# A change to a kernel

A Trainium2 kernel in Tile. Each change is traced through the code before it is run; then its result is given, and at the end why.

## The inputs

From the reference program:

~~~python
D_MODEL = 1024
BATCH = 1
SEQ = 512
DEPTH = 2
MIX_WIDTH = D_MODEL
CONV_WIDTH = MIX_WIDTH // 2
ATT_WIDTH = MIX_WIDTH - CONV_WIDTH
HEAD_DIM = 64
N_ATT_HEADS = ATT_WIDTH // HEAD_DIM
N_CONV_GROUPS = CONV_WIDTH // HEAD_DIM
CONV_K = 3
N_MEM = 256
N_XHEADS = 4
XHEAD_DIM = D_MODEL // N_XHEADS
D_FF = 2816
Q_BLOCK = 128
EPS = 1e-6
IN_COLS = 3 * CONV_WIDTH + 3 * ATT_WIDTH + N_ATT_HEADS
SPLITS = [CONV_WIDTH, 2 * CONV_WIDTH, 3 * CONV_WIDTH,
          3 * CONV_WIDTH + ATT_WIDTH, 3 * CONV_WIDTH + 2 * ATT_WIDTH,
          3 * CONV_WIDTH + 3 * ATT_WIDTH]
kernel_name = "hybrid_conv_fox_macaron_memxattn"
_drawn_inputs = setup_inputs
def setup_inputs(seed: int = 0) -> dict:
    key = jax.random.key(seed)
    ks = jax.random.split(key, 24)
    f32 = jnp.float32
    def w(k, shape, fan_in):
        return jax.random.normal(k, shape, f32) * (fan_in ** -0.5)
    def gain(k, shape):
        return 1.0 + 0.1 * jax.random.normal(k, shape, f32)
    return {
        "x": jax.random.normal(ks[0], (BATCH, SEQ, D_MODEL), f32),
        "mem": jax.random.normal(ks[1], (BATCH, N_MEM, D_MODEL), f32),
        "g_ffn1": gain(ks[2], (DEPTH, D_MODEL)),
        "w_ffn1_gu": w(ks[3], (DEPTH, D_MODEL, 2 * D_FF), D_MODEL),
        "w_ffn1_down": w(ks[4], (DEPTH, D_FF, D_MODEL), D_FF),
        "g_mix": gain(ks[5], (DEPTH, D_MODEL)),
        "w_mix_in": w(ks[6], (DEPTH, D_MODEL, IN_COLS), D_MODEL),
        "w_conv": w(ks[7], (DEPTH, CONV_K, CONV_WIDTH), CONV_K),
        "b_f": 2.0 + 0.5 * jax.random.normal(ks[8], (DEPTH, N_ATT_HEADS), f32),
        "g_conv_out": gain(ks[9], (DEPTH, CONV_WIDTH)),
        "g_att_out": gain(ks[10], (DEPTH, ATT_WIDTH)),
        "w_mix_out": w(ks[11], (DEPTH, MIX_WIDTH, D_MODEL), MIX_WIDTH),
        "g_xattn": gain(ks[12], (DEPTH, D_MODEL)),
        "g_mem": gain(ks[13], (DEPTH, D_MODEL)),
        "w_xq": w(ks[14], (DEPTH, D_MODEL, D_MODEL), D_MODEL),
        "w_xkv": w(ks[15], (DEPTH, D_MODEL, 2 * D_MODEL), D_MODEL),
        "w_xo": w(ks[16], (DEPTH, D_MODEL, D_MODEL), D_MODEL),
        "g_ffn2": gain(ks[17], (DEPTH, D_MODEL)),
        "w_ffn2_gu": w(ks[18], (DEPTH, D_MODEL, 2 * D_FF), D_MODEL),
        "w_ffn2_down": w(ks[19], (DEPTH, D_FF, D_MODEL), D_FF),
        "g_final": gain(ks[20], (D_MODEL,)),
    }
def setup_inputs(seed=0):
    import zlib
    import numpy as np
    out = dict(_drawn_inputs(seed))
    spreads = {}
    factors = {'g_xattn': 5.229, 'g_mem': 3.328}
    for name, (base, spread) in spreads.items():
        noise = np.random.default_rng([zlib.crc32(name.encode()), seed]).standard_normal(out[name].shape)
        drawn = base * np.exp(spread * noise) if base else spread * noise
        out[name] = __import__('jax').numpy.asarray(drawn.astype(out[name].dtype))
    for name, factor in factors.items():
        out[name] = (out[name] * factor).astype(out[name].dtype)
    return out
~~~

## The kernel

This version passes the check below. Parts that the changes do not touch are left out, as marked.

~~~python
from contextlib import ExitStack
import concourse.bass as bass
import concourse.tile as tile
from concourse import mybir
from concourse._compat import with_exitstack
F32 = mybir.dt.float32
F32R = mybir.dt.float32r
AF = mybir.ActivationFunctionType
ALU = mybir.AluOpType
AX = mybir.AxisListType
PSUM = bass.MemoryType.PSUM
P = 128
D = 1024
S = 512
NM = 256
DEPTH = 2
DFF = 2816
KD = D // P
CW = 512
NT = S // P
NH = 8
NXH = 4
EPS = 1e-6
CHUNKS = (256, 512, 512, 512, 512, 512)
C_ID, C_ONE, C_MASK, C_COEF = 0, 128, 256, 768
N_COEF = 12
N_CONST = C_COEF + N_COEF
BIG_BUFS = 12
UNIT_BUFS = 3
AHEAD = 2
T_BUFS = 56
class Weights:
    def __init__(self, nc, big_pool, unit_pool):
        self.nc, self.big_pool, self.unit_pool = nc, big_pool, unit_pool
        self.raws, self.units, self.limits = [], [], []
        self.loaded = self.freed = self.split = self.taken = 0
        self.tiles, self.ready = {}, {}
        self.limit, self.slow = 0, 0
    def big(self, shape, dt=F32):
        return self.big_pool.tile(
            list(shape), dt, name="big", tag="big", padded_shape=[P, 1024 // shape[2] , shape[2]]
        )
    def raw(self, w, k0, nk, *cols):
        limit = self.limit
        if self.slow:
            self.slow -= 1
            limit = min(limit, self.limits[-1])
        self.limits.append(limit)
        self.raws.append((w, k0, nk, cols))
        return len(self.raws) - 1
    def unit(self, r, pre=None, after=None):
        self.units.append((r, pre, after or (lambda: self.free(r))))
    def block(self, w, k0, nk, *cols):
        self.unit(self.raw(w, k0, nk, *cols))
    def quads(self, w, c0, n):
        r, tmp = {}, {}
        def raw(q, h):
            r[q, h] = self.raw(w, 2 * h + (4 if q[0] == "2" else 0), 2, (c0 + (DFF if q[1] == "2" else 0), n))
        def tt(out, a, b, op):
            self.nc.vector.tensor_tensor(out=out, in0=a, in1=b, op=op)
            return out
        def block(q, h):
            return self.tiles[r[q, h]]
        def keep():
            pass
        def t3(h):
            tmp[h] = self.big((P, 2, n))
            return tt(tmp[h], block("22", h), block("12", h), ALU.subtract)
        def t2(h):
            return tt(tmp[h], tmp[h], block("11", h), ALU.add)
        def t1(h):
            return tt(block("11", h), block("12", h), block("11", h), ALU.subtract)
        def t4(h):
            return tt(block("21", h), block("21", h), tmp.pop(h), ALU.subtract)
        def freeing(*qs):
            return lambda: [self.free(r[q]) for q in qs]
        def product(i):
            for h in range(2):
                if i == 1:
                    raw("11", h)
                    self.unit(r["11", h], None, keep)
                elif i == 7:
                    raw("22", h)
                    raw("12", h)
                    self.unit(None, lambda h=h: t3(h), keep)
                elif i == 2:
                    raw("21", h)
                    self.unit(r["21", h], None, keep)
                elif i == 6:
                    self.unit(None, lambda h=h: t2(h), keep)
                elif i == 5:
                    self.unit(None, lambda h=h: t1(h), freeing(("11", h), ("12", h)))
                elif i == 4:
                    self.unit(None, lambda h=h: t4(h), freeing(("21", h)))
                else:
                    self.unit(r["22", h], None, freeing(("22", h)))
        return product
    def free(self, r):
        del self.tiles[r]
        self.freed += 1
        self.load()
    def load(self, most=None):
        while self.loaded < len(self.raws) and self.loaded - self.freed < self.limits[self.loaded]:
            if most is not None and self.loaded >= most:
                break
            w, k0, nk, cols = self.raws[self.loaded]
            t = self.big((P, nk, sum(n for _, n in cols)))
            at = 0
            for c0, n in cols:
                self.nc.sync.dma_start(
                    out=t[:, :, at : at + n],
                    in_=w[k0 * P : (k0 + nk) * P, c0 : c0 + n].rearrange("(k p) c -> p k c", p=P),
                )
                at += n
            self.tiles[self.loaded] = t
            self.loaded += 1
    def prefetch(self, n=AHEAD):
        while self.split < len(self.units) and self.split < self.taken + n:
            r, pre, after = self.units[self.split]
            src = pre() if pre else self.tiles[r]
            hi, lo = (
                self.unit_pool.tile(list(src.shape), F32R, name=e, tag=e, padded_shape=[P, 1024 // src.shape[2], src.shape[2]])
                for e in ("whi", "wlo")
            )
            self.nc.scalar.copy(out=hi, in_=src)
            self.nc.vector.tensor_tensor(out=lo, in0=src, in1=hi.bitcast(F32), op=ALU.subtract)
            self.ready[self.split] = (hi, lo)
            self.split += 1
            after()
    def take(self):
        self.prefetch(1)
        u = self.ready.pop(self.taken)
        self.taken += 1
        self.prefetch()
        return u
@with_exitstack
def trunk(ctx, tc, a, consts, out):
    nc = tc.nc
    cpool = ctx.enter_context(tc.tile_pool(name="cpool", bufs=1))
    big_pool = ctx.enter_context(tc.tile_pool(name="big", bufs=BIG_BUFS))
    unit_pool = ctx.enter_context(tc.tile_pool(name="unit", bufs=UNIT_BUFS))
    tpool = ctx.enter_context(tc.tile_pool(name="t", bufs=T_BUFS))
    spool = ctx.enter_context(tc.tile_pool(name="small", bufs=8))
    pspool = ctx.enter_context(tc.tile_pool(name="ps", bufs=8, space=PSUM))
    def T(dt=F32, shape=(P, 512)):
        return tpool.tile(list(shape), dt, name="t", tag="t")
    def SM(n):
        return spool.tile([P, n], F32, name="s", tag="s", padded_shape=[P, 8])
    def PS():
        return pspool.tile([P, 512], F32, name="ps", tag="ps")
    mm = nc.tensor.matmul
    def mm3(ps, lhs, rhs, first, last):
        pairs = ((lhs[0], rhs[0]), (lhs[0], rhs[1]), (lhs[1], rhs[0]))
        for i, (x, y) in enumerate(pairs):
            mm(ps, x, y, start=first and i == 0, stop=last and i == 2)
    def split(src, shape=(P, 512), n=None):
        hi, lo = T(F32R, shape), T(F32R, shape)
        h, l = (hi, lo) if n is None else (hi[:, :n], lo[:, :n])
        nc.scalar.copy(out=h, in_=src)
        nc.vector.tensor_tensor(out=l, in0=src, in1=h.bitcast(F32), op=ALU.subtract)
        return hi, lo
    def split_scaled(src, col, shape=(P, 512), hi=None, lo=None):
        if hi is None:
            hi, lo = T(F32R, shape), T(F32R, shape)
        nc.scalar.activation(out=hi, in_=src, func=AF.Copy, scale=col)
        nc.vector.scalar_tensor_tensor(
            out=lo, in0=src, scalar=col, in1=hi.bitcast(F32), op0=ALU.mult, op1=ALU.subtract
        )
        return hi, lo
    cst = cpool.tile([P, N_CONST], F32, name="cst")
    nc.sync.dma_start(out=cst[:, :C_MASK], in_=consts[:, :C_MASK])
    ident = cst[:, C_ID : C_ID + P]
    ones = cst[:, C_ONE : C_ONE + P]
    def coef(i, n=1):
        return cst[:, C_COEF + i : C_COEF + i + n]
    names = ("g_ffn1", "g_mix", "g_xattn", "g_mem", "g_ffn2")
    grow = cpool.tile([P, P], F32, name="grow")
    gcol = cpool.tile([P, P], F32, name="gcol")
    grow1 = cpool.tile([16, P], F32, name="grow1")
    nc.scalar.dma_start(out=grow1, in_=a["g_ffn1"].rearrange("l (j p) -> (l j) p", p=P))
    bf_row = cpool.tile([1, DEPTH * NH], F32, name="bf_row")
    def load_small():
        for i, n in enumerate(names):
            if i:
                nc.scalar.dma_start(
                    out=grow[16 * i : 16 * i + 16, :], in_=a[n].rearrange("l (j p) -> (l j) p", p=P)
                )
        nc.scalar.dma_start(out=grow[80:88, :], in_=a["g_final"].rearrange("(j p) -> j p", p=P))
        nc.scalar.dma_start(
            out=grow[88:96, :], in_=a["g_conv_out"].rearrange("l (j p) -> (l j) p", p=P)
        )
        nc.scalar.dma_start(
            out=grow[96:104, :], in_=a["g_att_out"].rearrange("l (j p) -> (l j) p", p=P)
        )
        nc.scalar.dma_start(
            out=grow[104:128, :], in_=a["w_conv"].rearrange("l k (j p) -> (l k j) p", p=P)
        )
        nc.scalar.dma_start(out=bf_row, in_=a["b_f"].rearrange("(o l) h -> o (l h)", o=1))
        nc.scalar.dma_start(out=cst[:, C_MASK:], in_=consts[:, C_MASK:])
    xin = {}
    def load_x(h):
        for u in range(2):
            both = big_pool.tile([P, 2, 512], F32, name="big", tag="big")
            nc.sync.dma_start(
                out=both,
                in_=a["x"][0, u * 256 : (u + 1) * 256, h * 512 : (h + 1) * 512].rearrange(
                    "(t p) c -> p t c", p=P
                ),
            )
            for t in range(2):
                xin[2 * u + t, h] = both[:, t, :]
    load_x(0)
    W = Weights(nc, big_pool, unit_pool)
    for l in range(DEPTH):
        for which in (1, 2):
            gu, dn = a[f"w_ffn{which}_gu"][l], a[f"w_ffn{which}_down"][l]
            if which == 2:
                w_in, w_out = a["w_mix_in"][l], a["w_mix_out"][l]
                W.limit = 4
                for k in range(4):
                    W.block(w_in, 2 * k, 2, (2560, 512))
# ... lines 222 to 227 left out
                for c in range(2):
                    for k in range(4):
                        W.block(a["w_xkv"][l], 2 * k, 2, (D + 512 * c, 512))
                W.limit = BIG_BUFS - 4
                for n in ("w_xq", "w_xo"):
                    for c in range(KD):
                        W.block(a[n][l], 0, KD, (P * c, P))
                W.slow = 10
            W.limit = BIG_BUFS - 2
            product = {}
            for op, c, i in ffn_plan():
                c0 = sum(CHUNKS[:c])
                if op == "plain":
                    W.block(gu, 2 * i, 2, (c0, 256), (DFF + c0, 256))
                elif op == "product":
                    if c not in product:
                        product[c] = W.quads(gu, c0, CHUNKS[c])
                    product[c](i)
                elif op == "down":
                    W.block(dn, c0 // P, CHUNKS[c] // P, (256 * i, 256))
    W.load(2)
    load_x(1)
    W.load()
    gps = PS()
    nc.tensor.transpose(gps[:, :16], grow1, ident[:16, :16])
    nc.vector.tensor_copy(out=gcol[:, :16], in_=gps[:, :16])
    def small():
        ps = PS()
        nc.tensor.transpose(ps[:, :P], grow, ident)
        nc.vector.tensor_copy(out=gcol[:, 16:], in_=ps[:, 16:P])
        for l in range(DEPTH):
            for q in range(8):
                nc.vector.tensor_copy(
                    out=bf_rep[:, l, q], in_=bf_v[:, l, :].unsqueeze(2).broadcast_to([1, NH, 2])
                )
        for l in range(DEPTH):
            mm(
                ps[:, P + l : P + l + 1], bf_rep[:, l].rearrange("o q h d -> o (q h d)"),
                ones[0:1, 0:1], start=True, stop=True,
            )
        nc.vector.tensor_copy(out=bf_col, in_=ps[:, P : P + DEPTH])
    def gain(n, l, j):
        return gcol[:, 16 * names.index(n) + 8 * l + j :][:, :1]
    def col(i):
        return gcol[:, i : i + 1]
    bf_rep = cpool.tile([1, DEPTH, 8, NH, 2], F32, name="bf_rep")
    bf_v = bf_row.rearrange("o (l h) -> o l h", l=DEPTH)
    bf_col = cpool.tile([P, DEPTH], F32, name="bf_col")
    mhalf = cpool.tile([P, NT], F32, name="mhalf")
    nc.vector.memset(mhalf, -0.5)
    class Norm:
        def __init__(self, width):
            self.width, self.acc = width, None
        def add(self, src):
            sq = T()
            nc.scalar.activation(out=sq, in_=src, func=AF.Square)
            if self.acc is None:
                self.acc = sq
            else:
                nc.vector.tensor_add(out=self.acc, in0=self.acc, in1=sq)
        def column(self):
            ps = PS()
            for t in range(NT):
                nc.tensor.transpose(
                    ps[:, t * P : (t + 1) * P], self.acc[:, t * P : (t + 1) * P], ident
                )
            v = SM(NT)
            nc.vector.tensor_reduce(
                out=v, in_=ps.rearrange("p (t f) -> p t f", t=NT), axis=AX.X, op=ALU.add
            )
            nc.vector.tensor_scalar(
                out=v, in0=v, scalar1=1.0 / self.width, scalar2=EPS, op0=ALU.mult, op1=ALU.add
            )
            self.r = SM(NT)
            nc.gpsimd.tensor_tensor(out=self.r, in0=v, in1=mhalf, op=ALU.pow)
            self.acc = None
        def spread(self):
            ps = PS()
            for t in range(NT):
                nc.tensor.transpose(
                    ps[:, t * P : (t + 1) * P], self.r[:, t : t + 1].broadcast_to([P, P]), ident
                )
            self.rb = T()
            nc.scalar.copy(out=self.rb, in_=ps)
    class Normed:
        def __init__(self, g):
            self.g, self.norm, self.h = g, Norm(D), [None] * KD
        def add(self, j):
            self.h[j] = split_scaled(x[j], self.g(j))
            self.norm.add(x[j])
    def normed(n, l):
        return Normed(lambda j: gain(n, l, j))
    def project(ps, w, h, c0=0, ks=None, nk=KD, first=None, last=None, n=512):
        ks = range(nk) if ks is None else ks
        for k in ks:
            mm3(
                ps[:, :n], [u[:, k, c0 : c0 + P] for u in w], [u[:, :n] for u in h[k]],
                first=(k == 0) if first is None else first and k == ks[0],
                last=(k == nk - 1) if last is None else last and k == ks[-1],
            )
    class FfnNormed:
        def __init__(self, g):
            self.g, self.norm = g, Norm(D)
            self.f, self.h, self.s, self.made = {}, {}, {}, {}
        def add(self, j):
            f = self.f[j] = T()
            nc.scalar.activation(out=f, in_=x[j], func=AF.Copy, scale=self.g(j))
            self.h[j] = split(f)
            self.norm.add(x[j])
        def part(self, i, k):
            if i in (1, 2, 4):
                half = slice(256, 512) if i == 4 else slice(0, 256)
                return [e[:, half] for e in self.h[k if i == 1 else k + 4]]
            return [e[:, k % 2, :] for e in self.made[i, k // 2]]
        def prepare(self, i):
            for k in range(4):
                a, b = self.f[k], self.f.get(k + 4)
                if i == 7:
                    s = self.s[k] = T()
                    o = s[:, :256]
                    nc.vector.tensor_sub(out=o, in0=a[:, :256], in1=a[:, 256:])
                elif i == 6:
                    s = self.s[k]
                    o = s[:, 256:]
                    nc.vector.tensor_add(out=s[:, :256], in0=a[:, 256:], in1=b[:, 256:])
                    nc.vector.tensor_sub(out=o, in0=s[:, :256], in1=a[:, :256])
                elif i == 5:
                    o = self.s[k][:, :256]
                else:
                    o = self.s.pop(k)[:, 256:]
                    nc.vector.tensor_sub(out=o, in0=b[:, :256], in1=o)
                    del self.f[k], self.f[k + 4]
                if k % 2 == 0:
                    self.made[i, k // 2] = T(F32R, (P, 2, 256)), T(F32R, (P, 2, 256))
                hi, lo = self.part(i, k)
                nc.scalar.copy(out=hi, in_=o)
                nc.vector.tensor_tensor(out=lo, in0=o, in1=hi.bitcast(F32), op=ALU.subtract)
    def ffn_normed(n, l):
        return FfnNormed(lambda j: gain(n, l, j))
    def swiglu_half(n, after, early=None):
        s, act, turned, banks = {}, {}, {}, []
        def product(c, i):
            m = CHUNKS[c]
            bank = [PS()[:, :m] for _ in range(2)]
            for h in range(2):
                w = W.take()
                for k in range(2):
                    for e in range(2):
                        mm3(
                            bank[e], [z[:, e * P : (e + 1) * P] for z in n.part(i, 2 * h + k)],
                            [z[:, k, :] for z in w], h == k == 0, h == k == 1,
                        )
            if c == 1 and i == 1:
                n.prepare(3)
            r = n.norm.r
            for e in range(2):
                ps = bank[e]
                if i in (1, 7):
                    s[i, e] = T()[:, :m]
                    nc.scalar.copy(out=s[i, e], in_=ps)
                elif i == 2:
                    act[c, e] = g = T()[:, :m]
                    nc.vector.tensor_add(out=g, in0=ps, in1=s[1, e])
                    nc.scalar.activation(out=g, in_=g, func=AF.Silu, scale=r[:, e : e + 1])
                elif i == 6:
                    v = s[1, e]
                    nc.vector.tensor_add(out=v, in0=ps, in1=v)
                    nc.vector.tensor_add(out=s[7, e], in0=v, in1=s[7, e])
                elif i == 5:
                    s[5, e] = T()[:, :m]
                    nc.vector.tensor_add(out=s[5, e], in0=ps, in1=s[7, e])
                    nc.vector.tensor_add(out=s[1, e], in0=ps, in1=s[1, e])
                elif i == 4:
                    act[c, 2 + e] = g = s.pop((7, e))
                    nc.vector.tensor_add(out=g, in0=ps, in1=g)
                    nc.scalar.activation(out=g, in_=g, func=AF.Silu, scale=r[:, 2 + e : 3 + e])
                    nc.vector.scalar_tensor_tensor(
                        out=g, in0=s.pop((5, e)), scalar=r[:, 2 + e : 3 + e], in1=g,
                        op0=ALU.mult, op1=ALU.mult,
                    )
                else:
                    v, g = s.pop((1, e)), act[c, e]
                    nc.vector.tensor_add(out=v, in0=ps, in1=v)
                    nc.vector.scalar_tensor_tensor(
                        out=g, in0=v, scalar=r[:, e : e + 1], in1=g, op0=ALU.mult, op1=ALU.mult
                    )
        def plain(i):
            if not i:
                banks.extend(PS() for _ in range(NT))
            w = W.take()
            if early and i == 1:
                early()
            for k in range(2):
                for t in range(NT):
                    mm3(
                        banks[t], [z[:, t * P : (t + 1) * P] for z in n.h[2 * i + k]],
                        [z[:, k, :] for z in w], i == k == 0, i == 3 and k == 1,
                    )
            if i == 2:
                n.norm.column()
            if i:
                n.prepare({1: 7, 2: 6, 3: 5}[i])
            if i == 3:
                r = n.norm.r
                for t in range(NT):
                    act[0, t] = g = T()[:, :256]
                    nc.scalar.activation(out=g, in_=banks[t][:, :256], func=AF.Silu, scale=r[:, t : t + 1])
                    nc.vector.scalar_tensor_tensor(
                        out=g, in0=banks[t][:, 256:], scalar=r[:, t : t + 1], in1=g,
                        op0=ALU.mult, op1=ALU.mult,
                    )
                banks.clear()
        def turn(c):
            g = [act.pop((c, t)) for t in range(NT)]
            turned[c] = []
            for f in range(CHUNKS[c] // P):
                ps = PS()
                for t in range(NT):
                    nc.tensor.transpose(ps[:, t * P : (t + 1) * P], g[t][:, f * P : (f + 1) * P], ident)
                turned[c].append(split(ps))
        def down(c, i):
            nk = CHUNKS[c] // P
            w = W.take()
            for e in range(2):
                j = 2 * i + e
                ps = PS()
                project(ps, w, turned[c], c0=e * P, nk=nk)
                nc.vector.scalar_tensor_tensor(
                    out=x[j], in0=ps, scalar=0.5, in1=x[j], op0=ALU.mult, op1=ALU.add
                )
                if c == len(CHUNKS) - 1:
                    after.add(j)
            if i == 3:
                del turned[c]
        for op, c, i in ffn_plan():
            if op == "plain":
                plain(i)
            elif op == "product":
                product(c, i)
            elif op == "turn":
                turn(c)
                if early and c == 2:
                    small()
            else:
                down(c, i)
        n.h.clear()
        n.made.clear()
    class Conv:
        def __init__(self, l, n):
            self.l, self.n, self.norm, self.y = l, n, Norm(CW), []
            self.rb2 = T()
            nc.scalar.activation(out=self.rb2, in_=n.norm.rb, func=AF.Square)
        def step(self, kind, i):
            ps = PS()
            project(ps, W.take(), self.n.h)
            t = T()
            if kind == "zc":
# ... lines 485 to 487 left out
            if kind == "zb":
                nc.vector.tensor_mul(out=t, in0=ps, in1=self.n.norm.rb)
                nc.vector.tensor_mul(out=t, in0=t, in1=self.u)
                self.norm.add(t)
                self.y.append(t)
                return
            nc.vector.tensor_mul(out=t, in0=ps, in1=self.c)
            self.u = o = T()
            tap = [col(104 + 12 * self.l + 4 * k + i) for k in range(3)]
            nc.scalar.activation(out=o, in_=t, func=AF.Copy, scale=tap[2])
            for s, w in ((1, tap[1]), (2, tap[0])):
                nc.vector.scalar_tensor_tensor(
                    out=o[:, s:], in0=t[:, : 512 - s], scalar=w, in1=o[:, s:], op0=ALU.mult, op1=ALU.add
                )
    def scaled(y, norm, base):
        for i, t in enumerate(y):
            nc.vector.scalar_tensor_tensor(
                out=t, in0=t, scalar=col(base + i), in1=norm.rb, op0=ALU.mult, op1=ALU.mult
            )
            yield split(t)
    def forget_bias(l, n, ps, q):
        z, ab = T(), T()
        nc.vector.tensor_mul(out=z, in0=ps, in1=n.norm.rb)
        bf = bf_col[:, l : l + 1]
        nc.vector.tensor_scalar(out=z, in0=z, scalar1=bf, scalar2=None, op0=ALU.add)
        nc.vector.scalar_tensor_tensor(out=ab, in0=z, scalar=-1.0, in1=z, op0=ALU.mult, op1=ALU.min)
        nc.vector.tensor_scalar(out=z, in0=z, scalar1=0.0, scalar2=None, op0=ALU.min)
        nc.scalar.activation(out=ab, in_=ab, func=AF.Exp)
        nc.scalar.activation(out=ab, in_=ab, func=AF.Ln, bias=1.0)
        nc.vector.tensor_sub(out=z, in0=z, in1=ab)
        c = T()
        nc.vector.memset(ab, 1.0)
        nc.vector.tensor_tensor_scan(out=c, data0=ab, data1=z, initial=0.0, op0=ALU.mult, op1=ALU.add)
        hi = T(F32R)
        nc.scalar.copy(out=hi, in_=c)
# ... lines 523 to 536 left out
    def by_size(a, b, c):
        return [a[:, :P], b[:, : 2 * P], a[:, P:], c]
    def pair():
        both = W.big((P, 2, 512), F32R)
        return both[:, 0, :], both[:, 1, :]
    def mixer(l, n, after):
        wf_raw = spool.tile([P, KD, NH], F32, name="wf_raw", tag="wf_raw", bufs=1)
# ... lines 544 to 557 left out
        wf2 = spool.tile([P, KD, NH, 2], F32, name="wf2", tag="wf2", bufs=1)
        nc.vector.tensor_copy(out=wf2, in_=wf_raw.unsqueeze(3).broadcast_to([P, KD, NH, 2]))
        wf = [unit_pool.tile([P, KD, P], F32R, name=f"w{e}", tag=f"w{e}") for e in ("hi", "lo")]
        rep = wf2.rearrange("p k h d -> p k (h d)").unsqueeze(2).broadcast_to([P, KD, 8, 16])
        w4 = [e.rearrange("p k (q c) -> p k q c", q=8) for e in wf]
        nc.scalar.copy(out=w4[0], in_=rep)
# ... lines 564 to 579 left out
        norm = Norm(CW)
# ... lines 581 to 610 left out
        def scores(h):
# ... lines 612 to 632 left out
            wsm[h] = w
        def turn(h):
            w = wsm.pop(h)
            his, los, pss = ([f() for _ in range(3)] for f in (lambda: T(F32R), lambda: T(F32R), PS))
            for kt, ps in enumerate(by_size(*pss)[::-1]):
                for t in range(kt, NT):
                    nc.tensor.transpose(
                        ps[:, (t - kt) * P : (t - kt + 1) * P],
                        w[t][:, kt * P : (kt + 1) * P], ident,
                    )
            for i, m in ((2, 512), (1, 256), (0, 512)):
                hi, lo, ps = his[i][:, :m], los[i][:, :m], pss[i][:, :m]
                nc.scalar.copy(out=hi, in_=ps)
                nc.vector.tensor_tensor(out=lo, in0=ps, in1=hi.bitcast(F32), op=ALU.subtract)
            wt[h] = list(zip(by_size(*his)[::-1], by_size(*los)[::-1]))
# ... lines 648 to 665 left out
        def job(n):
            for _ in range(n):
                kind, i = jobs.pop(0)
                (head_rows if kind in "qk" else conv.step)(kind, i)
# ... lines 670 to 703 left out
    def memory_load():
        for t in range(2):
            for h in range(2):
                mem_in[t, h] = T()
                nc.sync.dma_start(
                    out=mem_in[t, h], in_=a["mem"][0, t * P : (t + 1) * P, h * 512 : (h + 1) * 512]
                )
# ... lines 711 to 761 left out
    def memory_values(m):
# ... lines 763 to 776 left out
        return v
    def cross_attention(l, n, kT, v, after):
        q = [None] * KD
        o = [None] * KD
# ... lines 781 to 798 left out
        def scores(h):
# ... lines 800 to 824 left out
            for tt in range(2):
                nc.gpsimd.tensor_tensor(
                    out=out[tt], in0=out[tt],
                    in1=inv[:, 2 * tt : 2 * tt + 2].unsqueeze(2).broadcast_to([P, 2, NM]), op=ALU.mult,
                )
            return out
        def turn(w):
            out = []
            for mt in range(2):
                ps = PS()
                for t in range(NT):
                    nc.tensor.transpose(
                        ps[:, t * P : (t + 1) * P], w[t // 2][:, t % 2, mt * P : (mt + 1) * P], ident
                    )
                out.append(split(ps))
            return out
        def weigh(h, w):
            for d in range(2):
                c0 = (h % 2) * 256 + d * P
                ps = PS()
                for mt in range(2):
                    mm3(ps, [e[:, c0 : c0 + P] for e in v[mt][h // 2]], w[mt], mt == 0, mt == 1)
                o[2 * h + d] = split(ps)
        ws, wt = {}, {}
        for h in range(NXH):
            query(2 * h)
            if h >= 2:
                weigh(h - 2, wt.pop(h - 2))
            if h >= 1:
                ws[h - 1] = scores(h - 1)
            query(2 * h + 1)
            if h >= 1:
                wt[h - 1] = turn(ws.pop(h - 1))
        n.h = None
        ws[3] = scores(3)
        weigh(2, wt.pop(2))
        pss = [PS() for _ in range(2)]
        ww = [W.take() for _ in range(2)]
        project(pss[0], ww[0], o, ks=range(0, 6), first=True, last=False)
        wt[3] = turn(ws.pop(3))
        project(pss[1], ww[1], o, ks=range(0, 6), first=True, last=False)
        weigh(3, wt.pop(3))
        def done(j, ps):
            nc.vector.tensor_add(out=x[j], in0=ps, in1=x[j])
            after.add(j)
        ps2, w2 = PS(), W.take()
        project(ps2, w2, o, ks=range(0, 6), first=True, last=False)
        for i in range(2):
            project(pss[i], ww[i], o, ks=range(6, 8), first=False, last=True)
            done(i, pss[i])
        project(ps2, w2, o, ks=range(6, 8), first=False, last=True)
        done(2, ps2)
        for j in range(3, KD):
            ps = PS()
            project(ps, W.take(), o)
            done(j, ps)
    class Final:
        def __init__(self):
            self.norm = Norm(D)
            self.out = [T() for _ in range(2 * NT)]
            self.held = []
        def add(self, j):
            self.norm.add(x[j])
            xg = T()
            nc.scalar.activation(out=xg, in_=x[j], func=AF.Copy, scale=col(80 + j))
            self.turn()
            self.held.append((j, xg))
        def turn(self):
            if not self.held:
                return
            j, xg = self.held.pop()
            ps = PS()
            for t in range(NT):
                nc.tensor.transpose(ps[:, t * P : (t + 1) * P], xg[:, t * P : (t + 1) * P], ident)
            for t in range(NT):
                dst = self.out[2 * t + j // 4][:, (j % 4) * P : (j % 4 + 1) * P]
                if t % 2:
                    nc.vector.tensor_copy(out=dst, in_=ps[:, t * P : (t + 1) * P])
                else:
                    nc.scalar.copy(out=dst, in_=ps[:, t * P : (t + 1) * P])
        def finish(self):
            self.norm.column()
            self.turn()
            for t in range(NT):
                for h in range(2):
                    o = self.out[2 * t + h]
                    r = self.norm.r[:, t : t + 1]
                    if h:
                        nc.vector.tensor_scalar(out=o, in0=o, scalar1=r, scalar2=None, op0=ALU.mult)
                    else:
                        nc.scalar.activation(out=o, in_=o, func=AF.Copy, scale=r)
                    nc.sync.dma_start(
                        out=out[0, t * P : (t + 1) * P, h * 512 : (h + 1) * 512], in_=o
                    )
    x = [cpool.tile([P, 512], F32, name=f"x{j}") for j in range(KD)]
    n = ffn_normed("g_ffn1", 0)
    def bring(js):
        for j in js:
            ps = PS()
            for t in range(NT):
                nc.tensor.transpose(
                    ps[:, t * P : (t + 1) * P], xin[t, j // 4][:, (j % 4) * P : (j % 4 + 1) * P], ident
                )
            nc.vector.tensor_copy(out=x[j], in_=ps)
            n.add(j)
    def second():
        bring(range(4, KD))
        xin.clear()
        load_small()
    nc.vector.memset(grow, 0.0)
    bring(range(4))
    W.prefetch()
    early = second
    final = None
    for l in range(DEPTH):
        n2 = normed("g_mix", l)
        swiglu_half(n, n2, early)
        early = None
        n3 = normed("g_xattn", l)
        kv = mixer(l, n2, n3)
        n4 = ffn_normed("g_ffn2", l)
        cross_attention(l, n3, *kv, n4)
        if l == DEPTH - 1:
            n = final = Final()
        else:
            n = ffn_normed("g_ffn1", l + 1)
        swiglu_half(n4, n)
    final.finish()
MIX_COL = {"q": 1536, "k": 2048, "zc": 512, "zv": 1024, "zb": 0}
_CONV = [(n, i) for i in range(4) for n in ("zc", "zv", "zb")]
_HEADS = [[("q", p), ("k", p)] for p in range(4)]
MIX = (
    _HEADS[0] + _CONV[:4] + _HEADS[1] + _CONV[4:6] + _HEADS[2] + _CONV[6:8] + _HEADS[3] + _CONV[8:]
)
MIX_FIRST = 5
MIX_STEP = [1, 3, 1, 3, 1, 3, 1, 1, 1, 0]
def ffn_plan():
    out, last = [("plain", 0, i) for i in range(4)], len(CHUNKS) - 1
    for c in range(1, len(CHUNKS)):
        d = [("down", c - 1, i) for i in range(4)]
        p = {i: ("product", c, i) for i in range(1, 8)}
        t = ("turn", c - 1, 0)
        out += [p[1], t, p[7], d[0], p[2], d[1], p[6], d[2], p[5], p[4], p[3], d[3]]
    out += [("turn", last, 0)] + [("down", last, i) for i in range(4)]
    return out
_INS = [
    "x", "mem", "g_ffn1", "w_ffn1_gu", "w_ffn1_down", "g_mix", "w_mix_in", "w_conv", "b_f",
    "g_conv_out", "g_att_out", "w_mix_out", "g_xattn", "g_mem", "w_xq", "w_xkv", "w_xo",
    "g_ffn2", "w_ffn2_gu", "w_ffn2_down", "g_final",
]
def _constants():
# ... lines 976 to 979 left out
    c[:, C_ONE : C_ONE + P] = 1.0
    c[:, C_MASK + 384 : C_MASK + 512] = np.where(i[None, :] > i[:, None], -3.0e38, 0.0)
    odd, block, head = i % 2, (i // 16) % 4, (i % 16) // 2
    k = C_COEF
# ... lines 984 to 992 left out
def kernel(**inputs):
    import numpy as np
    import concourse.bacc as bacc
    from concourse.bass_utils import run_bass_kernel_spmd
    nc = bacc.Bacc("TRN2", target_bir_lowering=False, num_devices=1)
    arrays, aps = {}, {}
    for name in _INS:
        v = np.ascontiguousarray(inputs[name])
        arrays[f"in_{name}"] = v
        aps[name] = nc.dram_tensor(
            f"in_{name}", v.shape, mybir.dt.from_np(v.dtype), kind="ExternalInput"
        ).ap()
    arrays["in_consts"] = _constants()
    consts = nc.dram_tensor("in_consts", (P, N_CONST), F32, kind="ExternalInput").ap()
    out = nc.dram_tensor("out_0", (1, S, D), F32, kind="ExternalOutput").ap()
# ... lines 1008 to 1012 left out
~~~

## The check

Each version is built for the chip and then run in the instruction-level simulator with its race detector on. The run must end, and the outputs must be finite and agree with the reference within bounds. A version can fail by a data race, a semaphore race, a deadlock, NaN or inf, wrong values, a read of memory that it has not written, or a refusal by the build. The simulator fills memory that was never written with NaN and refuses most reads of bytes that still belong to an earlier tile. Tile gives a tile its slot at its first write; tiles of one tag take their slots in the order in which the code first writes them, while other ready work may be reordered; a deadlock over slots is found when the kernel is built.

## Change 1, to the kernel above

~~~diff
--- before.py
+++ after.py
@@ -48,8 +48,8 @@
         self.limits.append(limit)
         self.raws.append((w, k0, nk, cols))
         return len(self.raws) - 1
-    def unit(self, r, pre=None, after=None):
-        self.units.append((r, pre, after or (lambda: self.free(r))))
+    def unit(self, r, pre=None, after=None, keep=False):
+        self.units.append((r, pre, after or (lambda: self.free(r)), keep))
     def block(self, w, k0, nk, *cols):
         self.unit(self.raw(w, k0, nk, *cols))
     def quads(self, w, c0, n):
@@ -116,12 +116,16 @@
             self.loaded += 1
     def prefetch(self, n=AHEAD):
         while self.split < len(self.units) and self.split < self.taken + n:
-            r, pre, after = self.units[self.split]
+            r, pre, after, keep = self.units[self.split]
             src = pre() if pre else self.tiles[r]
-            hi, lo = (
-                self.unit_pool.tile(list(src.shape), F32R, name=e, tag=e, padded_shape=[P, 1024 // src.shape[2], src.shape[2]])
-                for e in ("whi", "wlo")
-            )
+            if keep:
+                hi, lo = (self.big(src.shape, F32R) for _ in range(2))
+            else:
+                k, n = src.shape[1:]
+                hi, lo = (
+                    self.unit_pool.tile([P, k, n], F32R, name=e, tag=e, padded_shape=[P, 1024 // n, n])
+                    for e in ("whi", "wlo")
+                )
             self.nc.scalar.copy(out=hi, in_=src)
             self.nc.vector.tensor_tensor(out=lo, in0=src, in1=hi.bitcast(F32), op=ALU.subtract)
             self.ready[self.split] = (hi, lo)
@@ -173,6 +177,9 @@
     ones = cst[:, C_ONE : C_ONE + P]
     def coef(i, n=1):
         return cst[:, C_COEF + i : C_COEF + i + n]
+    warm = cpool.tile([1, 1], F32, name="warm")
+    nc.vector.memset(warm, 0.0)
+    nc.scalar.activation(out=warm, in_=warm, func=AF.Silu)
     names = ("g_ffn1", "g_mix", "g_xattn", "g_mem", "g_ffn2")
     grow = cpool.tile([P, P], F32, name="grow")
     gcol = cpool.tile([P, P], F32, name="gcol")
@@ -182,21 +189,20 @@
     def load_small():
         for i, n in enumerate(names):
             if i:
-                nc.scalar.dma_start(
+                nc.sync.dma_start(
                     out=grow[16 * i : 16 * i + 16, :], in_=a[n].rearrange("l (j p) -> (l j) p", p=P)
                 )
-        nc.scalar.dma_start(out=grow[80:88, :], in_=a["g_final"].rearrange("(j p) -> j p", p=P))
-        nc.scalar.dma_start(
+        nc.sync.dma_start(
             out=grow[88:96, :], in_=a["g_conv_out"].rearrange("l (j p) -> (l j) p", p=P)
         )
-        nc.scalar.dma_start(
+        nc.sync.dma_start(
             out=grow[96:104, :], in_=a["g_att_out"].rearrange("l (j p) -> (l j) p", p=P)
         )
-        nc.scalar.dma_start(
+        nc.sync.dma_start(
             out=grow[104:128, :], in_=a["w_conv"].rearrange("l k (j p) -> (l k j) p", p=P)
         )
-        nc.scalar.dma_start(out=bf_row, in_=a["b_f"].rearrange("(o l) h -> o (l h)", o=1))
-        nc.scalar.dma_start(out=cst[:, C_MASK:], in_=consts[:, C_MASK:])
+        nc.sync.dma_start(out=bf_row, in_=a["b_f"].rearrange("(o l) h -> o (l h)", o=1))
+        nc.sync.dma_start(out=cst[:, C_MASK:], in_=consts[:, C_MASK:])
     xin = {}
     def load_x(h):
         for u in range(2):
@@ -243,11 +249,15 @@
                     if c not in product:
                         product[c] = W.quads(gu, c0, CHUNKS[c])
                     product[c](i)
+                elif op == "down" and l == DEPTH - 1 and which == 2 and c == len(CHUNKS) - 1:
+                    W.limit = 4
+                    W.unit(W.raw(dn, c0 // P + 2 * (i % 2), 2, (512 * (i // 2), 512)), keep=True)
                 elif op == "down":
                     W.block(dn, c0 // P, CHUNKS[c] // P, (256 * i, 256))
     W.load(2)
     load_x(1)
     W.load()
+    load_small()
     gps = PS()
     nc.tensor.transpose(gps[:, :16], grow1, ident[:16, :16])
     nc.vector.tensor_copy(out=gcol[:, :16], in_=gps[:, :16])
@@ -364,7 +374,7 @@
                 nc.vector.tensor_tensor(out=lo, in0=o, in1=hi.bitcast(F32), op=ALU.subtract)
     def ffn_normed(n, l):
         return FfnNormed(lambda j: gain(n, l, j))
-    def swiglu_half(n, after, early=None):
+    def swiglu_half(n, after=None, early=None):
         s, act, turned, banks = {}, {}, {}, []
         def product(c, i):
             m = CHUNKS[c]
@@ -459,7 +469,55 @@
                     after.add(j)
             if i == 3:
                 del turned[c]
+        def leave(c):
+            xs, gfin = {}, [T(), T()]
+            for h in range(2):
+                g = a["g_final"][h * 512 : (h + 1) * 512].rearrange("(o d) -> o d", o=1)
+                nc.sync.dma_start(out=gfin[h], in_=g.broadcast_to([P, 512]))
+            for h in range(2):
+                for t in range(NT):
+                    ps = PS()
+                    for j in range(4):
+                        nc.tensor.transpose(
+                            ps[:, j * P : (j + 1) * P], x[4 * h + j][:, t * P : (t + 1) * P], ident
+                        )
+                    xs[t, h] = T()
+                    nc.scalar.copy(out=xs[t, h], in_=ps)
+            turn(c)
+            w = [W.take() for _ in range(4)]
+            for t in range(NT):
+                ss, v, r = SM(2), SM(1), SM(1)
+                for h in range(2):
+                    ps, o = PS(), xs[t, h]
+                    for k in range(4):
+                        mm3(
+                            ps, [e[:, t * P : (t + 1) * P] for e in turned[c][k]],
+                            [e[:, k % 2, :] for e in w[2 * h + k // 2]], k == 0, k == 3,
+                        )
+                    nc.vector.scalar_tensor_tensor(
+                        out=o, in0=ps, scalar=0.5, in1=o, op0=ALU.mult, op1=ALU.add
+                    )
+                    sq = T()
+                    nc.scalar.activation(out=sq, in_=o, func=AF.Square, accum_out=ss[:, h : h + 1])
+                nc.vector.tensor_add(out=v, in0=ss[:, 0:1], in1=ss[:, 1:2])
+                nc.vector.tensor_scalar(
+                    out=v, in0=v, scalar1=1.0 / D, scalar2=EPS, op0=ALU.mult, op1=ALU.add
+                )
+                nc.gpsimd.tensor_tensor(out=r, in0=v, in1=mhalf[:, 0:1], op=ALU.pow)
+                for h in range(2):
+                    o = xs.pop((t, h))
+                    nc.vector.scalar_tensor_tensor(
+                        out=o, in0=o, scalar=r, in1=gfin[h],
+                        op0=ALU.mult, op1=ALU.mult,
+                    )
+                    nc.sync.dma_start(
+                        out=out[0, t * P : (t + 1) * P, h * 512 : (h + 1) * 512], in_=o
+                    )
         for op, c, i in ffn_plan():
+            if after is None and c == len(CHUNKS) - 1 and op != "product":
+                if op == "turn":
+                    leave(c)
+                continue
             if op == "plain":
                 plain(i)
             elif op == "product":
@@ -878,44 +936,6 @@
             ps = PS()
             project(ps, W.take(), o)
             done(j, ps)
-    class Final:
-        def __init__(self):
-            self.norm = Norm(D)
-            self.out = [T() for _ in range(2 * NT)]
-            self.held = []
-        def add(self, j):
-            self.norm.add(x[j])
-            xg = T()
-            nc.scalar.activation(out=xg, in_=x[j], func=AF.Copy, scale=col(80 + j))
-            self.turn()
-            self.held.append((j, xg))
-        def turn(self):
-            if not self.held:
-                return
-            j, xg = self.held.pop()
-            ps = PS()
-            for t in range(NT):
-                nc.tensor.transpose(ps[:, t * P : (t + 1) * P], xg[:, t * P : (t + 1) * P], ident)
-            for t in range(NT):
-                dst = self.out[2 * t + j // 4][:, (j % 4) * P : (j % 4 + 1) * P]
-                if t % 2:
-                    nc.vector.tensor_copy(out=dst, in_=ps[:, t * P : (t + 1) * P])
-                else:
-                    nc.scalar.copy(out=dst, in_=ps[:, t * P : (t + 1) * P])
-        def finish(self):
-            self.norm.column()
-            self.turn()
-            for t in range(NT):
-                for h in range(2):
-                    o = self.out[2 * t + h]
-                    r = self.norm.r[:, t : t + 1]
-                    if h:
-                        nc.vector.tensor_scalar(out=o, in0=o, scalar1=r, scalar2=None, op0=ALU.mult)
-                    else:
-                        nc.scalar.activation(out=o, in_=o, func=AF.Copy, scale=r)
-                    nc.sync.dma_start(
-                        out=out[0, t * P : (t + 1) * P, h * 512 : (h + 1) * 512], in_=o
-                    )
     x = [cpool.tile([P, 512], F32, name=f"x{j}") for j in range(KD)]
     n = ffn_normed("g_ffn1", 0)
     def bring(js):
@@ -930,12 +950,10 @@
     def second():
         bring(range(4, KD))
         xin.clear()
-        load_small()
     nc.vector.memset(grow, 0.0)
     bring(range(4))
     W.prefetch()
     early = second
-    final = None
     for l in range(DEPTH):
         n2 = normed("g_mix", l)
         swiglu_half(n, n2, early)
@@ -945,11 +963,10 @@
         n4 = ffn_normed("g_ffn2", l)
         cross_attention(l, n3, *kv, n4)
         if l == DEPTH - 1:
-            n = final = Final()
+            swiglu_half(n4)
         else:
             n = ffn_normed("g_ffn1", l + 1)
-        swiglu_half(n4, n)
-    final.finish()
+            swiglu_half(n4, n)
 MIX_COL = {"q": 1536, "k": 2048, "zc": 512, "zv": 1024, "zb": 0}
 _CONV = [(n, i) for i in range(4) for n in ("zc", "zv", "zb")]
 _HEADS = [[("q", p), ("k", p)] for p in range(4)]
~~~

### Trace

1. The diff, hunk by hunk.
- `unit` stores a fourth field, `keep`.
- `prefetch` unpacks it. Kept units go to "big" tiles, the others to `unit_pool` tags "whi"/"wlo" (3 slots each), with `k, n = src.shape[1:]`.
- A `warm` [1,1] tile gets a memset, then a Silu in place.
- `load_small` moves to the sync queue, drops the `grow[80:88]` load, and is called after `W.load()` instead of at the end of `second`.
- The last "down" chunk gets four raws of [P,2,512] with limit 4 and keep.
- `leave` replaces the last `turn`/`down` of the last layer, and `Final` goes.
- The final loop calls `swiglu_half(n4)`.

2. `unit`/`prefetch`. The signature is `def prefetch(self, n=AHEAD)` and the loop test is `self.split < self.taken + n`. Inside the loop the else branch now does `k, n = src.shape[1:]`. Does this rebind the look-ahead? It is the same local name in the same function, not a generator scope, so yes.

First call, `W.prefetch()` after `bring(range(4))`: n=2, taken=0, split=0. Unit 0 is a plain block with cols (c0,256),(DFF+c0,256), so src is [P,2,512]. n becomes 512 and split 1. The test is now 1 < 0+512, so the loop goes on where it formerly stopped at split 2.

3. Does Python stop it with a missing raw? Plain units free one raw each, and each free calls `load`. A product chunk holds 8 raws (11, 22, 12, 21 for two h) under a limit of 10, and units 5, 4 and 3 free them. All are loaded when named, so no KeyError appears in the first half.

Units in that half: 4 plain + 5×14 product + 6×4 down = 98. The down units are 256 wide, so n is 256 or 512 and 98 is below both. The call runs on into the mixer: four w_in blocks of [P,2,512], units 98 to 101, keep n at 512. The mixer's 20 q/k/conv units follow in some order; lines 222 to 227 are left out. `Conv.step` uses `project(ps, W.take(), self.n.h)` with nk=8 and 128 columns, so these have width 128 and n=128. The loop therefore passes split 102 and, at any printed width, does not stop before about 128. One call writes over a hundred "whi" tiles before the first `take`.

4. Slots. "whi" has 3 slots. The hi of unit 3 needs the slot of unit 0, whose readers are the matmuls of `plain(0)`, later in the code. Could reordering rescue this? Those matmuls need only `n.h` and unit 0's pair, so a scheduler may pull them ahead. The first half could then drain in order; this alone does not prove a cycle.

5. The mixer. `wf = [unit_pool.tile([P, KD, P], F32R, name=f"w{e}", tag=f"w{e}") ...]` uses the tags "whi" and "wlo", first written by `nc.scalar.copy(out=w4[0], in_=rep)`. In code order this write now follows the hi of every unit through about 127, since the first call already issued them. Formerly only two or so units were ahead.

Tiles of one tag are first written in code order, so wf's write waits for unit 127's hi, which waits for the release of unit 124's. The 4 blocks and 20 projections end at unit 121, so units about 122 on belong to projections later in the code.

The PSUM tiles share one tag "ps", also first written in code order. The forget projection's bank comes before the later projections' banks, so these cannot start until wf exists. wf waits for the release of tiles whose readers wait for wf. That is a cycle on the slots, whatever the reordering. If the scheduler instead keeps each engine closer to code order, the fourth "whi" write blocks even sooner.

6. `warm`: memset, then Silu in place on [1,1], a written tile. It closes at the memset line.

7. `load_small` moved. Who writes `grow` last? The new call stands after `W.load()`, and `nc.vector.memset(grow, 0.0)` still stands before `bring(range(4))`, later in the code. Formerly `second` ran after the memset. Now the memset overwrites all 128 rows after the DMAs, ordered by the dependency on the tile. `small` then transposes zeros into `gcol[:, 16:]`: the gains of mix, xattn, mem and ffn2, the conv taps and the output gains all become 0. `gcol[:, :16]` comes from `grow1` and survives. The values would be finite and wrong. This is a second, definite fault, but it shows only in a run. `bf_row` and the mask columns of `cst` are not touched by the memset.

8. Kept units: raws of 2 k-tiles × 512 columns, four in all, i//2 choosing the column half and i%2 the k pair. `leave` reads `w[2 * h + k // 2]` at `k % 2`, which agrees. The limit of 4 raws plus 8 kept tiles makes 12, equal to `BIG_BUFS`.

9. `leave`: `gfin` is read from a DRAM broadcast with a contiguous last dim. `xs` copies x transposed, 8 tiles. `ss` gets its two columns from two `accum_out` writes before the add. `mhalf[:, 0:1]` was written by memset. The GpSimd pow has SBUF operands only, which respects the Trainium skill's rule that GpSimd cannot touch PSUM. Indices t and h cover all of `out`. Nothing fails here.

10. `Final` removed: its `column` and `turn` waits go with it, and `r` in `leave` is computed per t, so no reader is left behind.

11. Weighing. Two faults are certain on the printed lines: the rebound `n`, and the memset after the loads. The rebound `n` drives three-slot tags over a hundred tiles ahead and closes a slot cycle, which is found while the kernel is built, before any value exists. The zeroed gains would come second. The forecast is a deadlock.

Verdict before the run: it deadlocks (chance of passing: 2 in 100).

### Result

The version deadlocked.

~~~text
DeadlockException: Deadlock detected!
Tile wf2_12900 (needed by I-12901, InstTensorCopy from kernel.py::617) is waiting for a slot of tag 'wf2' (without tag= or offset=, a tile's tag is its name) of pool 'small' (bufs=1); all of that tag's slots are held by wf2_3286.
Tile whi_807 (needed by I-809, InstTensorCopy from kernel.py::129) is waiting for a slot of tag 'whi' (without tag= or offset=, a tile's tag is its name) of pool 'unit' (bufs=3); all of that tag's slots are held by whi_789, whi_795, whi_801.
Tile big_859 (needed by I-860, InstDMACopy from kernel.py::110) is waiting for a slot of tag 'big' (without tag= or offset=, a tile's tag is its name) of pool 'big' (bufs=12); all of that tag's slots are held by big_787, big_793, big_799, big_805, big_811, big_817, big_823, big_829, big_835, big_841, big_847, big_853.
If the tiles on a line above must be live at the same time, raise bufs= for their tag or give some of them another tag.
  line 1025, in kernel: with tile.TileContext(nc) as tc:
~~~

## Trying a fix

Steps 3 to 5 found it: the rebound `n` overruns the look-ahead. `whi_807` is a fourth split against three held slots, `big_859` a thirteenth against twelve, and `wf2_12900` waits for `wf2_3286`. Separate names restore two units; step 7's memset moves ahead of `load_small()`.

~~~diff
--- before.py
+++ after.py
@@ -122,7 +122,7 @@
                 hi, lo = (self.big(src.shape, F32R) for _ in range(2))
             else:
-                k, n = src.shape[1:]
+                nk, width = src.shape[1:]
                 hi, lo = (
-                    self.unit_pool.tile([P, k, n], F32R, name=e, tag=e, padded_shape=[P, 1024 // n, n])
+                    self.unit_pool.tile([P, nk, width], F32R, name=e, tag=e, padded_shape=[P, 1024 // width, width])
                     for e in ("whi", "wlo")
                 )
@@ -258,4 +258,5 @@
     load_x(1)
     W.load()
+    nc.vector.memset(grow, 0.0)
     load_small()
     gps = PS()
@@ -951,5 +952,4 @@
         bring(range(4, KD))
         xin.clear()
-    nc.vector.memset(grow, 0.0)
     bring(range(4))
     W.prefetch()
~~~

The loop bound keeps its argument, so at most two units are split ahead and three slots suffice. The memset now precedes the row loads, so the gains survive and rows 80 to 87 stay written. What remains is the untested tail: the limit of four raws and the eight kept tiles sum to the twelve "big" slots, and in `leave` the "t" tiles come near 56 if older ones linger. Both counts fit, so a pass is likely. Chance of passing: 87 in 100.

The patched version passed the check.

The run bears out that the patched version builds and its values agree; it was not run on a chip. The renaming cures the slot cycle, keeps every part of the change and adds no waits to the look-ahead. The memset hunk was never run alone, so step 7's fault rests on the code order. Moving the memset up to where `grow` is allocated would serve as well.

## Why change 1 failed

The deciding rule is the check's own: tiles of one tag get their slots in the code order of their first writes. The mixer's `wf` shares "whi" and "wlo" with the units, and `UNIT_BUFS = 3`. Before the change the shape was read without new names, so `n` kept the value it was called with, `AHEAD` or the 1 that `take` passes.

The second fault has its own rule: a write that stands later in the code replaces what the loads left in the same bytes. Before the change `second` called `load_small()` after the memset.

On a chip. The build stops while the instructions are being ordered, so no program exists and nothing reaches a chip.

The trace in hindsight. Steps 2 and 5 decided it: the rebound `n`, then `wf` behind a run of "whi" tiles. The message settles step 4's doubt: the first slots did drain, since whi_789 follows a load, big_787, that an earlier unit's free issued. It does not name the tile of step 5's "unit 127"; that tail rested on left-out lines, as did the forget projection's place and the order of banks.

To carry over. When a change unpacks a shape inside a loop, check every new name against the function's parameters and the loop's own test; a look-ahead bound that is overwritten can turn a small slot pool into a cycle, where a tile that the held slots' readers need comes later in the same tag.
